# A change to a kernel

A Trainium2 kernel in raw Bass. Each change is traced through the code before it is run; then its result is given, and at the end why.

## The inputs

From the reference program:

~~~python
D_MODEL = 1024
BATCH = 1
SEQ = 512
DEPTH = 2
CHUNK = 64
N_META = 16
Q_BLOCK = 128
ROPE_THETA = 500000.0
NORM_EPS = 1e-6
POOL_WINDOWS = (2, 4, 8, 16)
POOL_GROUP = D_MODEL // 8
POOL_WIDTH = POOL_GROUP * len(POOL_WINDOWS)
DA_HEADS = 4
DA_DIM = 64
DA_VDIM = 2 * DA_DIM
DA_QK = DA_HEADS * 2 * DA_DIM
DA_WIDTH = DA_HEADS * DA_VDIM
DA_ROPE = DA_DIM // 4
DA_SUBLN_EPS = 1e-5
RW_HEAD = 64
RW_WIDTH = D_MODEL // 2
RW_HEADS = RW_WIDTH // RW_HEAD
RW_DECAY_LORA = 64
RW_A_LORA = 64
RW_GATE_LORA = 128
RW_SHIFT_WIDTH = 3 * RW_WIDTH + RW_DECAY_LORA + RW_A_LORA + RW_GATE_LORA
RW_SPLITS = (RW_WIDTH, 2 * RW_WIDTH, 3 * RW_WIDTH, 3 * RW_WIDTH + RW_DECAY_LORA,
             3 * RW_WIDTH + RW_DECAY_LORA + RW_A_LORA)
RW_GN_EPS = 64e-5
N_BRANCH = 3
BRANCH_WIDTH = 512
IN_PARTS = (POOL_WIDTH, DA_QK, DA_QK, DA_WIDTH, RW_SHIFT_WIDTH, N_BRANCH * D_MODEL)
IN_WIDTH = sum(IN_PARTS)
IN_SPLITS = tuple(int(s) for s in np.cumsum(IN_PARTS)[:-1])
D_FF = 2816
def setup_inputs(seed=0):
    out = dict(first_inputs(seed))
    for name, value in second_inputs(seed + 1).items():
        if name != "x":
            out[name + "_2"] = value
    return out
def setup_inputs(seed=0):
    import zlib
    import numpy as np
    out = dict(_drawn_inputs(seed))
    spreads = {}
    factors = {}
    for name, (base, spread) in spreads.items():
        noise = np.random.default_rng([zlib.crc32(name.encode()), seed]).standard_normal(out[name].shape)
        drawn = base * np.exp(spread * noise) if base else spread * noise
        out[name] = jnp.asarray(drawn.astype(out[name].dtype))
    for name, factor in factors.items():
        out[name] = (out[name] * factor).astype(out[name].dtype)
    return out
~~~

## The kernel

This version passes the check below. Parts that the changes do not touch are left out, as marked.

~~~python
import math
import numpy as np
import concourse.bass as bass
from concourse import mybir
from contextlib import ExitStack
F32 = mybir.dt.float32
F32R = mybir.dt.float32r
I32 = mybir.dt.int32
ALU = mybir.AluOpType
ACT = mybir.ActivationFunctionType
AX = mybir.AxisListType
MUL, ADD, SUB, MAX, MIN = ALU.mult, ALU.add, ALU.subtract, ALU.max, ALU.min
# ... lines 13 to 15 left out
FIRST = (0, 12)
# ... lines 17 to 19 left out
NB = 23
NEX = 16
MINB = NEX
FIXED = NEX - 1
MOVED = NB - FIXED
def col_plan():
    at, n = {}, 0
    def add(name, w):
        nonlocal n
        at[name] = n
        n += w
# ... lines 31 to 104 left out
class Signal:
    def __init__(self, sem, step=1):
        self.sem, self.step, self.n, self.at, self.known, self.left = sem, step, 0, {}, False, 0
    def done(self, key):
        step = self.step + self.left
        self.n, self.left = self.n + step, 0
        assert self.at.setdefault(key, self.n) == self.n, key
        return self.sem, step
    def skip(self, *keys):
        for key in keys:
            self.left += self.step
            assert self.at[key] == self.n + self.left, key
    def __getitem__(self, key):
        return self.sem, self.at[key] if self.known else self.at.get(key, 1)
class Awaits:
    def __init__(self, e, seen=()):
        self.e, self.seen = e, dict(seen)
    def wait_ge(self, sem, value):
        if self.seen.get(sem.name, 0) < value:
            self.seen[sem.name] = value
            self.e.wait_ge(sem, value)
class Counting:
# ... lines 127 to 135 left out
    Else = __enter__ = op
    def __exit__(self, *a):
        return False
class Banks:
# ... lines 140 to 143 left out
        self.by, self.next, self.lim = [None] * 8, 0, 8
# ... lines 145 to 154 left out
    def await_empty(self, w, b, n=1):
        for x in range(b, b + n):
            if self.by[x]:
                name, key = self.by[x]
                w.wait_ge(*self.s[name][key])
# ... lines 160 to 164 left out
        self.rows, self.index, self.n = [], {}, 0
    def restart(self):
        self.n = 0
    def use(self, key, pieces, ended, split=True, lo="lo_dve"):
# ... lines 169 to 191 left out
    def c(self, name):
        o, w = self.cat[name]
        return self.K[:, o:o + w]
# ... lines 195 to 217 left out
def high_parts(k, e, w, upto):
    while k.hi_at < min(upto, len(k.slabs.rows)):
        i = k.hi_at
        k.hi_at += 1
        if k.slabs.rows[i][1]:
            n, hs = k.slabs.size(i), k.slabs.rows[i][4]
            w.wait_ge(*k.s[f"w{i % NRING}"][i])
            last = k.slabs.before(i)
# ... lines 226 to 229 left out
def low_parts(k, e, w, name, upto):
    while k.lo_at[name] < min(upto, len(k.slabs.rows)):
        i = k.lo_at[name]
        k.lo_at[name] += 1
        if k.slabs.rows[i][1] and k.slabs.rows[i][2] == name:
            n, hs = k.slabs.size(i), k.slabs.rows[i][4]
            w.wait_ge(*k.s["hi"][i])
            e.tensor_tensor(k.ringR[:, i % NRING, 0:n], k.ring[:, i % NRING, 0:n],
                            k.highR[:, hs, 0:n].bitcast(F32), SUB).then_inc(*k.s[name].done(i))
# ... lines 239 to 251 left out
def project_beside(k, e, w, slabs, rhs, made, at, n=T, cut=False):
# ... lines 253 to 353 left out
def rms_dve(k, e, w, st, rs, high, key):
    s = k.s
    def scaled(q, name, cols):
# ... lines 357 to 365 left out
def scaled_result_dve(k, e, w, dst, b, made, done, n=T):
# ... lines 367 to 440 left out
    slabs, events = f.log[at]
# ... lines 442 to 494 left out
STEPS = [12, 4, 5, 6, 7, 0, 1, 2, 3, 8, 9, 10, 11, 13]
DECAY = -math.exp(-0.5)
def inputs_pe(k, e, w, l):
    s, banks = k.s, k.banks
    P, A, V = s["lin_pe"], s["lin_act"], s["lin_dve"]
# ... lines 500 to 521 left out
    slab = lambda i: k.slabs.use(("lin", l, i), [("w_in", (l,), 0, 8, (16 + STEPS[i]) * 128, 128)],
                                 ("lin_pe", (l, "in", i)) if i else ("ahead_pe", (("mix", l), 7)),
                                 lo="lo_pool" if 6 <= i <= 11 else "lo_dve")
    first, st = slab(0), ("mix", l)
# ... lines 526 to 531 left out
    slabs = [slab(1), slab(2)]
# ... lines 533 to 553 left out
    P, A, V = s["lin_pe"], s["lin_act"], s["lin_dve"]
# ... lines 555 to 597 left out
    P, A, V = s["lin_pe"], s["lin_act"], s["lin_dve"]
# ... lines 599 to 687 left out
def along(k, e, j, b, left, right, of, to, at=0):
# ... lines 689 to 698 left out
def core_pe(k, e, w, l, fill):
    s, banks = k.s, k.banks
    P, V, A = s["core_pe"], s["core_dve"], s["core_act"]
# ... lines 702 to 704 left out
    for j, (t0, n) in enumerate(TILES):
# ... lines 706 to 792 left out
        last = "R"
        if j:
# ... lines 795 to 807 left out
            last = "XX"
# ... lines 809 to 871 left out
    P, V, A = s["core_pe"], s["core_dve"], s["core_act"]
# ... lines 873 to 878 left out
        def turned(kind, dst, b):
            w.wait_ge(*P[key(("turn", kind))])
            e.copy(dst[0:n], k.PS[0:n, b, :].rearrange("p (q x) -> p q x", q=4)).then_inc(*A.done(key(("turned", kind))))
# ... lines 882 to 923 left out
    P, V, A = s["core_pe"], s["core_dve"], s["core_act"]
# ... lines 925 to 1074 left out
    s, banks = k.s, k.banks
    P, V, A = s["att_pe"], s["att_dve"], s["att_act"]
# ... lines 1077 to 1123 left out
    def turned(u):
        j, h = UNITS[u]
        n = TILES[j][1]
        banks.await_empty(w, 4, 2)
        w.wait_ge(*V[l, "ab", u])
        for kt in range(j + 1):
            k0, kn = TILES[kt]
            out = k.PS[0:kn, 5, 0:n] if kt == 0 else k.PS[0:kn, 4, (kt - 1) * 128:(kt - 1) * 128 + n]
            ins = e.transpose(out, k.AB[u % 2][0:n, k0:k0 + kn], k.c("id")[0:n, 0:n])
        ins.then_inc(*P.done((l, "turned", u)))
# ... lines 1134 to 1163 left out
    P, V, A = s["att_pe"], s["att_dve"], s["att_act"]
# ... lines 1165 to 1181 left out
    def turned(u):
        j, h = UNITS[u]
        n = TILES[j][1]
        w.wait_ge(*P[l, "turned", u])
        ins = e.copy(k.AT[u % 2][0:16, 0, 0:n], k.PS[0:16, 5, 0:n])
        if j:
            ins = e.copy(k.AT[u % 2][:, 1:j + 1, 0:n], k.PS[:, 4, 0:128 * j].rearrange("p (a t) -> p a t", a=j))
        ins.then_inc(*A.done((l, "at", u)))
# ... lines 1190 to 1232 left out
    for it in range(3):
# ... lines 1234 to 1239 left out
    P, V, A, G = s["att_pe"], s["att_dve"], s["att_act"], s["att_pool"]
# ... lines 1241 to 1364 left out
def merge_pe(k, e, w, l):
    s, banks = k.s, k.banks
# ... lines 1367 to 1377 left out
    slab = lambda m: k.slabs.use(("out", l, m), [("w_out", (l,), 0, 8, m * 128, 128)], ("out_pe", (l, m)))
    rhs = lambda q, a, ln: (k.MH[:, q, t0 + a:t0 + a + ln], k.MR[:, q, t0 + a:t0 + a + ln])
    first = [slab(0), slab(1)]
# ... lines 1381 to 1420 left out
def merge_dve(k, e, w, l):
    s, at = k.s, k.banks.at
    own, n_own = slice(FIRST[l], T), T - FIRST[l]
# ... lines 1424 to 1472 left out
    s, banks = k.s, k.banks
# ... lines 1474 to 1508 left out
def ffn_pe(k, e, w, l):
    s, banks = k.s, k.banks
    beside, rest = ada_steps(l)
    slab = lambda f, p: k.slabs.use(("up", l, f, p), [("ffn_up", (l,), 0, 8, (22 * p + f) * 128, 128)],
# ... lines 1513 to 1563 left out
def ffn_act(k, e, w, l):
    s, at = k.s, k.banks.at
    A = s["ffn_act"]
    own = slice(T - k.kept[l], T)
# ... lines 1568 to 1576 left out
    def part(f):
# ... lines 1578 to 1580 left out
        e.copy(k.gated(f)[0][:, own], k.HF[:, f, own]).then_inc(*s["part_act"].done((l, "hf", f)))
# ... lines 1582 to 1623 left out
def ffn_dve(k, e, w, l):
    s, at = k.s, k.banks.at
    V = s["ffn_dve"]
    n = k.kept[l]
    own = slice(T - n, T)
# ... lines 1629 to 1633 left out
    beside, rest = ada_steps(l)
    def part(f):
        w.wait_ge(*s["part_act"][l, "hf", f])
        high, low = k.gated(f)
        e.tensor_tensor(low[:, own], k.HF[:, f, own], high[:, own].bitcast(F32), SUB).then_inc(*s["part_dve"].done((l, "hf", f)))
    for f in range(NFF):
# ... lines 1640 to 1642 left out
        for p in range(2):
# ... lines 1644 to 1657 left out
            e.tensor_scalar(cv[:, own], r[:, 530 - n:530], tap(2), None, MUL).then_inc(*V.done((l, "tap", f, p, 2)))
# ... lines 1659 to 1669 left out
    e.tensor_tensor(k.HF[:, NFF - 1, own], cv[0][:, own], cv[1][:, own], MUL).then_inc(*V.done((l, "gated")))
# ... lines 1671 to 1699 left out
def ffn_pool(k, e, w, l):
# ... lines 1701 to 1703 left out
    for f in range(NFF - 1):
        w.wait_ge(*s["ffn_act"][l, "silu", f])
        w.wait_ge(*s["ffn_dve"][l, "tap", f, 1, 0])
        own = slice(T - k.kept[l], T)
        e.tensor_tensor(k.HF[:, f, own], k.CV[f % 2][0][:, own], k.CV[f % 2][1][:, own], MUL).then_inc(*s["ffn_pool"].done((l, f)))
NREF = 6
def weighted_dve(k, e, w, q):
    V = k.s["final_dve"]
# ... lines 1712 to 1734 left out
    A, V = k.s["final_act"], k.s["final_dve"]
# ... lines 1736 to 1761 left out
def final_pe(k, e, w):
    s, banks, one = k.s, k.banks, k.c("one")
    P, V, A = s["final_pe"], s["final_dve"], s["final_act"]
# ... lines 1765 to 1773 left out
    w.wait_ge(*V["last"])
# ... lines 1775 to 1787 left out
def final_act(k, e, w):
    s, at = k.s, k.banks.at
    P, V, A = s["final_pe"], s["final_dve"], s["final_act"]
# ... lines 1791 to 1796 left out
    for q in range(8):
        w.wait_ge(*V["scaled", q])
# ... lines 1799 to 1808 left out
def final_dve(k, e, w):
    s, at = k.s, k.banks.at
    P, V, A = s["final_pe"], s["final_dve"], s["final_act"]
# ... lines 1812 to 1814 left out
    e.scalar_tensor_tensor(out=k.FL7, in0=k.final_square(7), scalar=1e-5, in1=k.shifted_square(7), op0=MUL,
                           op1=ADD).then_inc(*V.done("last"))
# ... lines 1817 to 1821 left out
    def scaled(q):
# ... lines 1823 to 1825 left out
        e.scalar_tensor_tensor(out=k.UU2[:, q], in0=k.UU2[:, q], scalar=k.MOD[:, 8 + q:9 + q], in1=k.RS, op0=MUL,
                               op1=MUL).then_inc(*V.done(("scaled", q)))
# ... lines 1828 to 1846 left out
def zero_results(k, e, w):
# ... lines 1848 to 1852 left out
    for i in range(FIXED, NB):
        e.dma_start(k.ys[128 * i:128 * i + 128, :], zt).then_inc(*s["zero_results"].done("all" if i == NB - 1 else i))
def ln_pe(k, e, w, st, src, tmp, nt, made, first=0):
    sums_pe(k, e, w, st, src, nt, made, first)
    squares_pe(k, e, w, st, tmp, nt, first)
def sums_pe(k, e, w, st, src, nt, made, first=0):
    s, banks = k.s, k.banks
# ... lines 1860 to 1865 left out
def squares_pe(k, e, w, st, tmp, nt, first=0):
    s, banks = k.s, k.banks
# ... lines 1868 to 1872 left out
def ln_act(k, e, w, st, dst, tmp, rs, nt, width, scale, shift, func=ACT.Identity, after=None):
# ... lines 1874 to 1883 left out
    for q in range(nt):
        w.wait_ge(*s["ln_dve"][st, "scaled", q])
# ... lines 1886 to 1890 left out
def ln_dve(k, e, w, st, src, dst, rs, nt, width, after=None):
    s, at = k.s, k.banks.at
    V = s["ln_dve"]
# ... lines 1894 to 1899 left out
    for q in range(nt):
        e.tensor_tensor(dst(q), dst(q), rs, MUL).then_inc(*V.done((st, "scaled", q)))
# ... lines 1902 to 1907 left out
    A = k.s["ln_act"]
# ... lines 1909 to 1918 left out
    V = k.s["ln_dve"]
# ... lines 1920 to 1926 left out
    V = k.s["ln_dve"]
# ... lines 1928 to 1941 left out
def mixer_pe(k, e, w):
    s, banks = k.s, k.banks
    b = banks.place(w, "mod")
    w.wait_ge(*s["ada_dve"][47, "mod"])
    e.transpose(k.PS[0:48, b, 0:128], k.MOD, k.c("id")).then_inc(*s["row_pe"].done("mod"))
    banks.emptied_by(b, 1, "row_dve", "mod")
    slab = lambda m: k.slabs.use(("in2", m), [("w_in_2", (0,), 0, 8, m * 128, 128)], ("in2_pe", m))
    rhs = lambda q, a, n: (k.UHm[:, q, a:a + n], k.URm[:, q, a:a + n])
    slabs = [slab(m) for m in ORDER[0:3]]
# ... lines 1951 to 1961 left out
    P, V, A = s["hgrn_pe"], s["hgrn_dve"], s["hgrn_act"]
    chunk = lambda c: slice(128 * c, 128 * c + 128)
    for h in range(4):
        banks.await_empty(w, 4 + h)
# ... lines 1966 to 1972 left out
    for c in range(4):
        banks.await_empty(w, c)
# ... lines 1975 to 1978 left out
    def scores(lev):
        b, (kl, ql) = 4 + 2 * (lev % 2), k.level[lev % 3]
        banks.await_empty(w, b, 2)
# ... lines 1982 to 1988 left out
    def turned_keys(c):
        b = c % 2
        banks.await_empty(w, b)
# ... lines 1992 to 1996 left out
    def summed(c):
        b = 2 + c % 2
        banks.await_empty(w, b)
# ... lines 2000 to 2005 left out
    def from_state(c):
        w.wait_ge(*V["state", c])
        w.wait_ge(*V["qe"])
        for h in range(4):
            if c == 1:
                banks.await_empty(w, h)
# ... lines 2012 to 2031 left out
    for h in range(4):
        for c in range(4):
            ins = mm(e, k.PS[:, h, chunk(c)], k.VTm[:, c, chunk(h)], k.WK[h][:, chunk(c)], False, c == 3)
        ins.then_inc(*P.done(("gather", h)))
    banks.next = 4
# ... lines 2037 to 2045 left out
def out2_pe(k, e, w):
    s, banks = k.s, k.banks
    mixed = lambda q, i: tuple(x[:, 128 * i:128 * i + 128] for x in (k.GHm[:, q], k.lowm[q // 4][:, q % 4]))
    def turn(i):
        b = 4 + 2 * (i % 2)
        banks.await_empty(w, b, 2)
# ... lines 2052 to 2057 left out
    def slab(half, x):
        ended = ("slab", x) if half == 0 and x < 3 else ("z", half, 3)
# ... lines 2060 to 2066 left out
    for x in range(4):
# ... lines 2068 to 2071 left out
        for i in range(4):
            if x == 0:
                banks.await_empty(w, i)
# ... lines 2075 to 2078 left out
        if x < 3:
            ins.then_inc(*s["out2_pe"].done(("slab", x)))
# ... lines 2081 to 2085 left out
    slabs = [slab(1, x) for x in range(4)]
    for i in range(4):
        banks.await_empty(w, 4 + i)
# ... lines 2089 to 2093 left out
def mixer_act(k, e, w):
    s, at = k.s, k.banks.at
    A, V, P = s["hgrn_act"], s["hgrn_dve"], s["hgrn_pe"]
# ... lines 2097 to 2111 left out
        elif kind in (0, 3):
# ... lines 2113 to 2155 left out
    def turned(c):
        w.wait_ge(*P["KT", c])
        e.copy(k.KT2[:, c, :], k.PS[:, c % 2, :]).then_inc(*A.done(("KT", c)))
# ... lines 2159 to 2169 left out
    high_parts(k, e, w, k.slabs.index["out2", 4])
    for h in range(4):
        w.wait_ge(*P["gather", h])
# ... lines 2173 to 2193 left out
    for q in range(4):
        w.wait_ge(*s["ln_dve"]["conv", "scaled", q])
# ... lines 2196 to 2200 left out
    high_parts(k, e, w, k.slabs.index["out2", 7] + 1)
    for i in range(5):
        if i:
# ... lines 2204 to 2211 stand in the diff
    for part in range(2):
        w.wait_ge(*s["route_pe"]["turned", i])
        if i >= 2:
            w.wait_ge(*s["route_pe"]["router", i - 2])
        e.copy(k.uT[i % 2][:, 4 * part:4 * part + 4], k.PS[:, b + part, :].rearrange("p (q t) -> p q t", q=4)).then_inc(
            *s["route_act"].done(("turned", i, part)))
def mixer_dve(k, e, w):
    s, at = k.s, k.banks.at
    A, V, P, C = s["hgrn_act"], s["hgrn_dve"], s["hgrn_pe"], s["conv_dve"]
# ... lines 2221 to 2234 left out
    taps, ready, last = [0] * 4, 0, 0
    def conv(n):
        nonlocal last
        for _ in range(n):
            q = min(range(ready), key=lambda x: (taps[x] == 31, x == last, taps[x]))
# ... lines 2240 to 2251 left out
            last = q
# ... lines 2253 to 2302 left out
        elif kind in (1, 3):
# ... lines 2304 to 2321 left out
    for h in range(4):
        w.wait_ge(*P["scores", 7, h])
        e.tensor_tensor(k.WK[h].rearrange("p (c t) -> p c t", c=4), k.PS[:, 4 + h, :].rearrange("p (c t) -> p c t", c=4),
                        k.c("id").unsqueeze(1).broadcast_to([128, 4, 128]), MUL).then_inc(*V.done(("masked", 7, h)))
# ... lines 2326 to 2374 left out
    def own(i):
        b = 4 + 2 * (i % 2)
        w.wait_ge(*s["row_pe"]["x", i])
        w.wait_ge(*s["row_dve"]["bias"])
        w.wait_ge(*s["final_dve"]["columns"])
        e.scalar_tensor_tensor(out=k.z[i].rearrange("p (a t) -> p a t", a=2), in0=k.PS[:, b:b + 2, :],
                               scalar=k.fscale[:, i:i + 1],
                               in1=k.row["b_out"].rearrange("p (a t) -> p a t", a=2), op0=MUL, op1=ADD).then_inc(
            *s["row_dve"].done(("x", i)))
# ... lines 2384 to 2387 left out
    low_parts(k, e, w, "lo_dve", k.slabs.index["out2", 4])
    w.wait_ge(*s["row_a"]["ln1_b"])
    e.tensor_tensor(k.row["b_out"], k.row["b_out"], k.row["g1"], MUL).then_inc(*s["row_dve"].done("bias"))
    w.wait_ge(*s["ln_act"]["conv", "rstd"])
    for q in range(4):
        e.tensor_tensor(k.QF[:, q], k.QF[:, q], k.RS, MUL).then_inc(*N.done(("conv", "scaled", q)))
# ... lines 2394 to 2403 stand in the diff
        t, z = k.half[i % 2], k.z[i][:, cols]
        w.wait_ge(*s["out2_pe"]["z", half, i])
        if half or i >= 2:
            w.wait_ge(*(O["z", half, i - 2] if i >= 2 else O["z", 0, 2 + i]))
        e.tensor_tensor(t, k.PS[:, 4 * half + i, :], k.row["g1"][:, cols], MUL).then_inc(*O.done(("z", half, i, "scaled")))
        w.wait_ge(*O["z", half, i, "scaled"])
        w.wait_ge(*s["row_dve"]["x", i])
# ... lines 2411 to 2416 stand in the diff
            add(1, i)
            mean_dve(k, e, w, "ln1", i, ("first", "second"), O["z", 1, i])
        if i:
            w.wait_ge(*s["row_b"]["sh2"])
            w.wait_ge(*s["row_dve"]["x", 3])
            rows_dve(k, e, w, "mod2", i - 1, k.x1[i - 1], k.whole[1], k.u[i - 1], k.row["sc2"], k.row["sh2"])
        if i < 4:
            rows_dve(k, e, w, "ln1", i, k.z[i], k.whole[0], k.x1[i], k.row["ln1_g"], k.row["ln1_b"],
                     k.stat("mod2", "first", i))
            mean_dve(k, e, w, "mod2", i, ("first",), N["ln1", "out", i])
def mixer_pool(k, e, w):
    s = k.s
    w.wait_ge(*s["row_dve"]["mod"])
    e.dma_start(k.modrow, k.adab[0:48, 0:128]).then_inc(*s["row_mod"].done("mod"))
# ... lines 2431 to 2438 left out
    w.wait_ge(*s["row_mod"]["mod"])
    for name in ("g1", "b_out", "ln1_g", "ln1_b"):
        fetch(name, "row_a")
    for name in ("sc2", "sh2"):
        fetch(name, "row_b")
    fetch("g2", "row_d")
    for i in range(4):
        w.wait_ge(*s["ln_dve"]["mod2", "out", i])
        e.dma_start(k.ug[128 * i:128 * i + 128, :], k.u[i]).then_inc(*s["u_out"].done(i))
    w.wait_ge(*s["u_out"][3])
# ... lines 2449 to 2469 left out
def unread(k, e, b, n):
    for _ in range(n):
        mm(e, k.PS[:, b, 0:256], k.c("one"), k.c("hrs")[:, 0:256], True, True)
def routing_pe(k, e, w):
    s, banks = k.s, k.banks
# ... lines 2475 to 2485 stand in the diff
                              k.c("id"))
# ... lines 2487 to 2496 stand in the diff
    w.wait_ge(*s["route_dve"]["route", 5])
    unread(k, e, 5, 3)
# ... lines 2499 to 2506 left out
    def table():
        banks.await_empty(w, 6)
        for c in range(8):
            w.wait_ge(*s["route_dve"]["place", c // 4])
            ins = mm(e, k.PS[:, 6, 0:2 * NB], k.place[:, c], k.what[:, c], c == 0, c == 7)
# ... lines 2512 to 2514 left out
def first_rows_pe(k, e, w, table):
    k.banks.next = 2
    for part in range(2):
        b = k.banks.place(w, ("block rows", 0, part))
        if part == 0:
            unread(k, e, b, 4)
            w.wait_ge(*k.s["route_dve"]["slots"])
            unread(k, e, b, 4)
# ... lines 2523 to 2529 left out
        ins.then_inc(*k.s["moe_pe"].done((0, "rows", part)))
        k.banks.emptied_by(b, 1, "moe_dve", (0, "rows", part))
def routing_act(k, e, w):
    s = k.s
    w.wait_ge(*s["route_pe"]["router", 3])
    k.both = False
    e.activation(q1(k.R[0]), k.PS[:, 4, 0:64], ACT.Sigmoid).then_inc(*s["route_act"].done("sigmoid"))
def routing_dve(k, e, w):
    s = k.s
    R = k.R
# ... lines 2540 to 2544 left out
    own = lambda x: q2(x).unsqueeze(3).broadcast_to([128, 16, 4, 4])
# ... lines 2546 to 2552 left out
    pair, more, same = k.pairs
    t = step.after()
    e.tensor_tensor(pair, own(sb), other(sb), ADD).then_inc(*t)
    e.tensor_tensor(more, other(sb), own(sb), ALU.is_gt).then_inc(*step.on())
    e.tensor_tensor(same, other(sb), own(sb), ALU.is_equal).then_inc(*step.on())
# ... lines 2558 to 2563 left out
    e.tensor_tensor(more, more, same, ADD).then_inc(*step.on())
    t = step.after()
    e.tensor_reduce(gm, tiles4(best), AX.X, MAX).then_inc(*t)
    e.tensor_reduce(q2(rank), more, AX.X, ADD).then_inc(*step.on())
# ... lines 2568 to 2595 left out
    blocks, ci, first = k.r16[3:6]
# ... lines 2597 to 2632 left out
    e.tensor_tensor(k.past, wide(k.SL, NB + 1), starts.unsqueeze(1).broadcast_to([128, 8, NB + 1]), ALU.is_ge).then_inc(*t)
    t = step.after()
    e.tensor_reduce(k.nth, k.past, AX.X, ADD).then_inc(*t)
    e.tensor_tensor(k.within, k.past[:, :, 0:NB], k.past[:, :, 1:NB + 1], SUB).then_inc(*step.on())
    t = step.after()
    e.scalar_tensor_tensor(out=k.nth, in0=k.nth, scalar=-128.0, in1=k.SL, op0=MUL, op1=ADD).then_inc(*t)
    e.tensor_tensor(k.what[:, :, 0:NB], k.within, wide(names, NB), MUL).then_inc(*step.on())
    e.tensor_tensor(k.what[:, :, NB:2 * NB], k.within, wide(k.CS, NB), MUL).then_inc(*step.on())
# ... lines 2641 to 2647 left out
    e.tensor_copy(k.tok, k.PS[:, 6, 0:NB]).then_inc(*D.done("tokens"))
    e.tensor_copy(k.WS, k.PS[:, 6, NB:2 * NB]).then_inc(*D.done("weights"))
# ... lines 2650 to 2664 left out
    e.tensor_copy(k.idx, k.SL).then_inc(*D.done("index"))
# ... lines 2666 to 2670 left out
def expert_high(k, e, w, *which):
    for g in which:
        if g < 12 * NB:
            raw, _, high = expert_slab(k, g)
            w.wait_ge(*k.s[f"expert{g % NRAW}"][g])
            if g >= 12:
                w.wait_ge(*k.s["moe_pe"]["slab", g - 12])
            elif g < 2:
                w.wait_ge(*k.s["route_pe"]["router", 3])
            elif 3 <= g < 7:
                w.wait_ge(*k.s["ln_dve"]["mod2", "out", 3])
            elif g in (7, 10):
                w.wait_ge(*k.s["u_out"][3])
                w.wait_ge(*k.s["moe_pe"][0, "rows", 1])
            elif g == 11:
                w.wait_ge(*k.s["route_pe"]["table"])
            e.copy(high, raw).then_inc(*k.s["moe_act"].done(("high", g)))
def expert_low(k, e, w, *which):
    for g in which:
        if g < 12 * NB:
            raw, low, high = expert_slab(k, g)
            w.wait_ge(*k.s["moe_act"]["high", g])
            e.tensor_tensor(low, raw, high.bitcast(F32), SUB).then_inc(*k.s["moe_dve"].done(("low", g)))
def turn_pe(k, e, w, bk):
    k.banks.next = 2
    for part in range(2):
# ... lines 2697 to 2701 left out
        ins.then_inc(*k.s["moe_pe"].done((bk, "rows", part)))
# ... lines 2703 to 2706 left out
def turn_act(k, e, w, bk):
    for part in range(2):
        src, (high, low) = rows_of(k, bk, part)
        if bk >= 2:
            w.wait_ge(*k.s["moe_pe"]["slab", 12 * (bk - 2) + 7])
        w.wait_ge(*k.s["moe_pe"][bk, "rows", part])
        e.copy(high, src).then_inc(*k.s["moe_act"].done((bk, "rows", part)))
def turn_dve(k, e, w, bk):
    for part in range(2):
        src, (high, low) = rows_of(k, bk, part)
        w.wait_ge(*k.s["moe_act"][bk, "rows", part])
# ... lines 2718 to 2722 left out
def head_pe(k, e, w, bk):
    P, V = k.s["moe_pe"], k.s["moe_dve"]
    x = k.UB[bk % 2]
    g = 12 * bk
    k.banks.next = 0
    b = k.banks.place(w, ("gate", bk))
    for i in range(4):
# ... lines 2730 to 2734 left out
        ins.then_inc(*P.done(("slab", g + i)))
    k.banks.emptied_by(b, 1, "moe_act", (bk, "silu"))
def tail_pe(k, e, w, bk, more):
    s, banks = k.s, k.banks
    P, V = s["moe_pe"], s["moe_dve"]
# ... lines 2740 to 2757 left out
        banks.next = 1 - half
# ... lines 2759 to 2765 left out
    def down(q):
# ... lines 2767 to 2771 left out
        if q < 2:
            w.wait_ge(*s["moe_act"][bk, "turned", 0])
# ... lines 2774 to 2783 left out
        ins.then_inc(*P.done(("slab", g + 8 + q)))
# ... lines 2785 to 2787 left out
    for i in range(4):
        up(1, i).then_inc(*P.done(("slab", g + 4 + i)))
# ... lines 2790 to 2795 left out
def head_act(k, e, w, bk):
    s, at = k.s, k.banks.at
    P, V, A = s["moe_pe"], s["moe_dve"], s["moe_act"]
    g = 12 * bk
    if bk:
        w.wait_ge(*V[bk - 1, "out"])
        o = 128 * (bk - 1 if bk <= FIXED else bk)
        e.dma_start(k.ys[o:o + 128, :], k.YB).then_inc(*s["result"].done(bk - 1))
# ... lines 2804 to 2806 left out
    w.wait_ge(*P["slab", g + 3])
    k.both = False
    e.activation(k.SI, k.PS[:, at["gate", bk], :], ACT.Silu).then_inc(*A.done((bk, "silu")))
def tail_act(k, e, w, bk, more):
    s, at = k.s, k.banks.at
    P, A = s["moe_pe"], s["moe_act"]
    g = 12 * bk
    def turned(half):
        if bk:
            w.wait_ge(*P["slab", g - 1])
        w.wait_ge(*P[bk, "turned", half])
        e.copy(k.HTH if half else k.HT2,
               k.PS[:, at["product", bk, half], 0:256].rearrange("p (k t) -> p k t", k=2)).then_inc(
            *A.done((bk, "turned", half)))
    def ahead(*which):
        if more:
            expert_high(k, e, w, *which)
        elif bk + 1 < NB:
            A.skip(*[("high", x) for x in which])
    if more:
        turn_act(k, e, w, bk + 1)
    elif bk + 1 < NB:
        A.skip((bk + 1, "rows", 0), (bk + 1, "rows", 1))
# ... lines 2830 to 2833 left out
    if more:
        expert_high(k, e, w, g + 16, g + 17)
    if 1 <= bk <= 4:
        w.wait_ge(*s["ln_dve"]["mod2", "out", 3])
        e.activation(k.x1[bk - 1], k.x1[bk - 1], ACT.Identity, scale=ALPHA).then_inc(*A.done(("scaled", bk - 1)))
def last_places_dve(k, e, w):
    step = Chain(w, k.s["moe_dve"], "last places")
    beyond = k.r16[4][:, 15:16]
    places = k.colr("route", 140, 268)
    for x, place in ((k.tok, "tokens"), (k.WS, "weights")):
        w.wait_ge(*k.s["route_dve"][place])
        t = step.after()
        e.tensor_copy(k.kept_at[:, 0:MOVED], x[:, FIXED:NB]).then_inc(*t)
        t = step.after()
        if x is k.tok:
            w.wait_ge(*k.s["moe_pe"][0, "rows", 1])
# ... lines 2850 to 2854 left out
                               op0=ALU.is_lt, op1=MUL).then_inc(*t)
        e.tensor_scalar(k.late, k.c("bi"), beyond, k.kept_at[:, 0:1], ALU.is_equal, MUL).then_inc(*step.on())
# ... lines 2857 to 2862 stand in the diff
    expert_low(k, e, w, g + 6, g + 7, g + 10, g + 11)
def tail_dve(k, e, w, bk, more):
    s, at = k.s, k.banks.at
    P, V, A = s["moe_pe"], s["moe_dve"], s["moe_act"]
    g = 12 * bk
    def product(half):
# ... lines 2869 to 2872 left out
        w.wait_ge(*(P["slab", g + 7] if half else P[bk, "first half"]))
        e.tensor_tensor(k.HB[:, cols], k.PS[:, at["up2", bk, half], 0:256], k.SI[:, cols], MUL).then_inc(
            *V.done((bk, "product", half)))
    def turned():
        at_product = k.PS[:, at["product", bk, 1], 0:256].rearrange("p (k t) -> p k t", k=2)
        if bk:
            w.wait_ge(*P["slab", g - 1])
        w.wait_ge(*A[bk, "turned", 1])
        e.tensor_tensor(k.HTL, at_product, k.HTH.bitcast(F32), SUB).then_inc(*V.done((bk, "turned", 1)))
    def ahead(*which):
        if more:
# ... lines 2884 to 2899 stand in the diff
        last_places_dve(k, e, w)
    if bk:
        w.wait_ge(*s["result"][bk - 1])
# ... lines 2903 to 2909 stand in the diff
def fetch_rows(k, e, w, bk):
    w.wait_ge(*k.s["moe_pe"][bk - 1, "rows", 1])
    if bk == FIXED:
        w.wait_ge(*k.s["moe_dve"][k.moved_at])
    e.indirect_dma_start(k.GG, None, k.ug, bass.IndirectOffsetOnAxis(ap=k.tok[:, bk:bk + 1], axis=0)).then_inc(
        *k.s["rows"].done(bk))
def slab_free(k, w, g):
    s = k.s
    if g >= NRAW:
        w.wait_ge(*s["moe_pe"]["slab", g - NRAW])
    elif g < 4:
        w.wait_ge(*s["ln_pe"]["conv", 3])
    elif g < 7:
        w.wait_ge(*s["out2_pe"]["z", 1, 3])
    elif g < 10:
        w.wait_ge(*s["out2_dve"]["z", 1, 3])
    elif g < 14:
# ... lines 2927 to 2929 left out
def fetch_slabs(k, e, w, bk):
# ... lines 2931 to 2933 left out
    for i in range(12):
# ... lines 2935 to 2939 left out
        else:
            src = k.wmoe[i // 4, bass.ds(at, 1)].rearrange("a p n -> (a p) n")
        e.dma_start(expert_slab(k, g)[0], src[:, cols]).then_inc(*s[f"expert{g % NRAW}"].done(g))
def blocks(k, e, w, own, head, tail):
    for bk in range(MINB - 1):
        head(k, e, w, bk)
        tail(k, e, w, bk, True)
    head(k, e, w, MINB - 1)
    w.wait_ge(*k.s["route_dve"]["count"])
    used = e.value_load(k.nblk[0:1, 0:1], min_val=MINB, max_val=NB)
    def rest(bk):
        before, by = k.s[own].n, list(k.banks.by)
        with e.If(used > bk):
            inner = Awaits(e)
            tail(k, e, inner, bk - 1, True)
            head(k, e, inner, bk)
            if bk + 1 < NB:
                rest(bk + 1)
            else:
                tail(k, e, inner, bk, False)
        with e.Else():
# ... lines 2961 to 2966 stand in the diff
        if bk == 3:
            w.wait_ge(*k.s["u_out"][3])
            for i, name in ((3, "ln2_g"), (4, "ln2_b")):
                e.dma_start(k.row[name], k.rowsin[i].unsqueeze(0).broadcast_to([128, 1024])).then_inc(
# ... lines 2971 to 2979 stand in the diff
        if bk == FIXED:
            w.wait_ge(*s["route_dve"]["experts"])
        fetch_slabs(k, e, w, bk)
    w.wait_ge(*s["route_dve"]["count"])
    used = e.value_load(k.nblk[0:1, 0:1], min_val=MINB, max_val=NB)
# ... lines 2985 to 2993 stand in the diff
    s = k.s
    def add(i, mat, x, first=False, last=False):
        for half in range(2):
# ... lines 2997 to 3009 stand in the diff
    for i in range(4):
        if i % 2:
# ... lines 3012 to 3017 left out
                *A.done(("ln2", "mean", i)))
        rows_act(k, e, w, "ln2", i, k.GB[i][1], A if i % 2 else k.s["ln_dve"])
# ... lines 3020 to 3031 stand in the diff
    def normed(i):
        out = k.GB[i][0]
# ... lines 3034 to 3042 left out
    normed(0)
    summed(2)
# ... lines 3045 to 3061 stand in the diff
        nonlocal at
        step(k, e, w, l, at)
        at += 1
    return fill
def program_pe(k, e):
    w, s = Awaits(e), k.s
    w.wait_ge(*s["one"]["all"])
# ... lines 3069 to 3080 left out
        k.banks.lim = 6
# ... lines 3082 to 3085 left out
        k.banks.lim = 8
# ... lines 3087 to 3091 left out
    blocks(k, e, w, "moe_pe", head_pe, tail_pe)
    combine_pe(k, e, w)
def program_act(k, e):
    w, s = Awaits(e), k.s
    for l in range(2):
# ... lines 3097 to 3099 left out
        w.wait_ge(*s["cols"]["all"])
# ... lines 3101 to 3117 left out
def program_dve(k, e):
    w, s = Awaits(e), k.s
    for value, x in k.eps.items():
        e.memset(x, value).then_inc(*s["consts"].done(value))
    for l in range(2):
        k.fill_at["dve"] = 0
        fill = follow(fill_dve, k, e, w, l)
        w.wait_ge(*s["cols"]["all"])
# ... lines 3126 to 3144 left out
def program_pool(k, e):
    w, s = Awaits(e), k.s
    w.wait_ge(*s["x3"]["all"])
    w.wait_ge(*s["cols"]["all"])
    w.wait_ge(*s["load"]["cst"])
    for l in range(2):
        fill = follow(lambda k, e, w, l, at: low_parts(k, e, w, "lo_pool", k.fill[l].log[at][0] + AHEAD - 1),
                      k, e, w, l)
        low_parts(k, e, w, "lo_pool", k.slabs.index["lin", l, 13] + AHEAD)
# ... lines 3154 to 3158 left out
            fill()
        merge_pool(k, e, w, l)
        ffn_pool(k, e, w, l)
# ... lines 3162 to 3168 stand in the diff
    for i in range(4):
        c = slice(2 * T * i, 2 * T * i + 2 * T)
        e.dma_start(k.Xf[:, c], k.xin[:, c]).then_inc(*s[f"x{i}"].done("all"))
        if i == 0:
            e.dma_start(k.COLS, k.cols).then_inc(*s["cols"].done("all"))
# ... lines 3174 to 3198 left out
SIGNALS = ("consts", "ahead_pe", "rms_pe", "rms_act", "rms_dve", "part_act", "part_dve", "hi", "lo_dve", "lo_pool", "gate_pe", "gate_act",
           "pool_pe", "pool_act", "pool_dve", "zero_pool", "lin_pe", "lin_act", "lin_dve",
           "core_pe", "core_act", "core_dve", "core_pool", "post_pe", "post_act",
           "post_dve", "att_pe", "att_act", "att_dve", "att_pool", "merge_pe", "merge_dve", "merge_pool", "out_pe",
           "out_dve", "up_pe", "down_pe", "down_dve", "ffn_act", "ffn_dve", "ffn_pool", "ada_pe", "ada_dve", "ln_pe",
           "ln_act", "ln_dve", "in2_pe", "in2_act", "in2_dve", "conv_dve", "hgrn_pe", "hgrn_act", "hgrn_dve",
# ... lines 3205 to 3211 stand in the diff
    k.cat, nk = const_plan()
    k.cols_at, ncol = col_plan()
# ... lines 3214 to 3218 left out
    k.idx = ctx.enter_context(nc.sbuf_tensor("IDXI", [128, 8], I32))[:, :]
    k.nblk = ctx.enter_context(nc.sbuf_tensor("NBI", [128, 1], I32))[:, :]
    k.tok = ctx.enter_context(nc.sbuf_tensor("TOKI", [128, NB], I32))[:, :]
# ... lines 3222 to 3225 left out
    ctx.enter_context(nc.sbuf_tensor("MEM", [128, 16 * T + nb + 29600 + 16], F32))
# ... lines 3227 to 3232 left out
    ring, A = at("RING", F32, rg, nb), at("ARENA", F32, ar, 29600)
# ... lines 3234 to 3252 left out
    k.scaled = {"mix": lambda q: before_core[:, q], "ffn": lambda q: k.H[:, q]}
# ... lines 3254 to 3326 left out
    k.x1, k.u = [[x[:, 1024 * i:1024 * i + 1024] for i in range(4)] for x in (k.Xf, k.Hf)]
# ... lines 3328 to 3337 left out
    k.CS, k.SL, k.nth, k.WS = buf(8), buf(8), buf(8), buf(NB)
    past = buf(8 * NB + 8)
    k.past, k.within = tiles(past), tiles(buf(8 * NB))
    k.kept_at, k.early, k.late = [past[:, 16 * i:16 * i + n] for i, n in enumerate((MOVED + 1, MOVED, MOVED))]
    k.what, k.place = tiles(buf(16 * NB)), tiles(A[:, 3976:5000])
# ... lines 3343 to 3349 left out
    k.WH = [at(f"WH{i}", F32R, ar + a, 1024) for i, a in enumerate((13312, 14336, 15360, 20600, 21624, 22648, 23672))]
    k.WH += [at("HXG", F32R, 8 * T + 2048, 1024), None, None, at("HXH", F32R, 8 * T + 3072, 1024), parts["HX"]]
# ... lines 3352 to 3357 stand in the diff
    k.HT2 = tiles(ring[:, 7680:7936], 2)
    k.HTH, k.HTL = [tiles(at(name, F32R, rg + a, 256), 2) for name, a in (("HTH", 7936), ("HTL", 8192))]
    dram = lambda name, shape: nc.dram_tensor(name, shape, F32).ap()
    k.gates, k.xkeep = dram("gates", [48, 128, T]), dram("xkeep", [128, 8 * T])
    k.ug, k.ys = dram("ug", [512, 1024]), dram("ys", [NB * 128, 1024])
    k.modrow = dram("modrow", [48, 128])
def start_over(k):
# ... lines 3365 to 3369 left out
    k.hi_at, k.lo_at, k.gate_open = 0, {"lo_dve": 0, "lo_pool": 0}, False
# ... lines 3371 to 3378 left out
        k.slabs, k.banks = Slabs(), Banks(k.s)
# ... lines 3380 to 3426 left out
        for name, idx, k0, nk, c0, ncol in pieces:
# ... lines 3428 to 3437 left out
        parts.append(np.concatenate(cut, axis=1).reshape(-1))
# ... lines 3439 to 3459 left out
    rows = dr("rows", (5, 1024), "ExternalInput")
    outp = dr("outp", (512, 1024), "ExternalOutput")
    slabs = build(nc, xin, cin, kin, kin2, wm, rows, outp)
# ... lines 3463 to 3466 left out
~~~

## The check

Each version is built for the chip and then run in the instruction-level simulator with its race detector on. The run must end, and the outputs must be finite and agree with the reference within bounds. A version can fail by a data race, a semaphore race, a deadlock, NaN or inf, wrong values, a read of memory that it has not written, or a refusal by the build. The simulator fills memory that was never written with NaN and refuses most reads of bytes that still belong to an earlier tile.

## Change 1, to the kernel above

~~~diff
--- before.py
+++ after.py
@@ -2204,8 +2204,11 @@
             rows_act(k, e, w, "mod2", i - 1, k.x1[i - 1])
         if i < 4:
             rows_act(k, e, w, "ln1", i, k.z[i])
-        if i:
-            turned_act(k, e, w, i - 1)
+        if 2 <= i < 4:
+            turned_act(k, e, w, i - 2)
+        if i == 3:
+            turned_act(k, e, w, 2)
+    turned_act(k, e, w, 3)
 def turned_act(k, e, w, i):
     s = k.s
     b = 2 * (i % 2)
@@ -2394,10 +2397,10 @@
     own(0)
     for q in range(4, 8):
         low(q)
-    for i in range(1, 4):
+    for i in range(1, 3):
         own(i)
         low_parts(k, e, w, "lo_dve", k.slabs.index["out2", 4 + i])
-    low_parts(k, e, w, "lo_dve", k.slabs.index["out2", 7] + 1)
+    low_parts(k, e, w, "lo_dve", k.slabs.index["out2", 7])
     O = s["out2_dve"]
     def add(half, i):
         cols = slice(512 * half, 512 * half + 512)
@@ -2411,6 +2414,9 @@
         e.scalar_tensor_tensor(out=z, in0=t, scalar=k.fshift[:, i:i + 1], in1=z, op0=ADD, op1=ADD,
                                accum_out=k.stat("ln1", ("first", "second")[half], i)).then_inc(*O.done(("z", half, i)))
     for i in range(4):
+        if i == 3:
+            low_parts(k, e, w, "lo_dve", k.slabs.index["out2", 7] + 1)
+            own(3)
         add(0, i)
     for i in range(5):
         if i < 4:
@@ -2475,11 +2481,9 @@
     rw = k.colr("router_w_2", 0, 128).rearrange("p (k e) -> p k e", k=8)
     w.wait_ge(*s["load"]["cst2"])
     banks.await_empty(w, 4)
-    for i in range(4):
+    def turned(i):
         b = 2 * (i % 2)
         banks.await_empty(w, b, 2)
-        if i:
-            unread(k, e, b, 3)
         w.wait_ge(*s["ln_dve"]["mod2", "out", i])
         for q in range(8):
             ins = e.transpose(k.PS[:, b + q // 4, (q % 4) * 128:(q % 4) * 128 + 128], k.u[i][:, 128 * q:128 * q + 128],
@@ -2487,10 +2491,21 @@
         ins.then_inc(*s["route_pe"].done(("turned", i)))
         banks.emptied_by(b, 1, "route_act", ("turned", i, 0))
         banks.emptied_by(b + 1, 1, "route_act", ("turned", i, 1))
+    def router(i):
         for q in range(8):
             w.wait_ge(*s["route_act"]["turned", i, q // 4])
             ins = mm(e, k.PS[:, 4, 16 * i:16 * i + 16], k.uT[i % 2][:, q], rw[:, q, :], q == 0, q == 7)
         ins.then_inc(*s["route_pe"].done(("router", i)))
+    turned(0)
+    turned(1)
+    router(0)
+    banks.await_empty(w, 0)
+    unread(k, e, 0, 8)
+    turned(2)
+    router(1)
+    router(2)
+    turned(3)
+    router(3)
     banks.emptied_by(4, 1, "route_act", "sigmoid")
     banks.await_empty(w, 5)
     unread(k, e, 5, 5)
@@ -2857,6 +2872,13 @@
         t = step.after()
         e.tensor_tensor(x[:, FIXED:NB], k.early, k.late, ADD).then_inc(*t)
     k.moved_at = step.ends()
+def gathered_dve(k, e, w, i, n):
+    s = k.s
+    w.wait_ge(*s["moe_act"]["scaled", i])
+    w.wait_ge(*s[f"gather{i}{n}"]["all"])
+    if n:
+        w.wait_ge(*s["sum_dve"]["gathered", i, 0])
+    e.tensor_tensor(k.x1[i], k.x1[i], k.got[i][n], ADD).then_inc(*s["sum_dve"].done(("gathered", i, n)))
 def head_dve(k, e, w, bk):
     g = 12 * bk
     w.wait_ge(*k.s["row_d"]["g2"])
@@ -2884,16 +2906,25 @@
             expert_low(k, e, w, *which)
         elif bk + 1 < NB:
             V.skip(*[("low", x) for x in which])
+    def gathered(*which):
+        if not more:
+            for i, n in which:
+                gathered_dve(k, e, w, i, n)
     if more:
         turn_dve(k, e, w, bk + 1)
-    elif bk + 1 < NB:
-        V.skip((bk + 1, "rows", 0), (bk + 1, "rows", 1))
+    else:
+        s["sum_dve"].n = s["ended"].n = 0
+        if bk + 1 < NB:
+            V.skip((bk + 1, "rows", 0), (bk + 1, "rows", 1))
     ahead(g + 12)
     product(0)
+    gathered((0, 0))
     ahead(g + 13)
     product(1)
+    gathered((0, 1))
     ahead(g + 14)
     turned()
+    gathered((1, 0), (1, 1), (2, 0))
     if more:
         expert_low(k, e, w, g + 15, g + 16, g + 17)
     if bk == 2:
@@ -2903,7 +2934,6 @@
     if bk >= FIXED:
         w.wait_ge(*V[k.moved_at])
     w.wait_ge(*P["slab", g + 11])
-    s["ended"].n = 0
     e.scalar_tensor_tensor(out=two(k.YB), in0=k.PS[:, at["down2", bk]:at["down2", bk] + 2, :],
                            scalar=k.WS[:, bk:bk + 1], in1=two(k.row["g2"]), op0=MUL, op1=MUL).then_inc(
         *(V.done((bk, "out")) if more else s["ended"].done("all")))
@@ -2961,6 +2991,22 @@
             k.s[own].n, k.banks.by = before, by
             tail(k, e, Awaits(e), bk - 1, False)
     rest(MINB)
+def gathers_pool(k, e, w, last):
+    s = k.s
+    g = 12 * last
+    for i in range(4):
+        for n in range(2):
+            s[f"gather{i}{n}"].n = 0
+            if (i, n) == (0, 0):
+                w.wait_ge(*s["moe_pe"]["slab", g + 3])
+                w.wait_ge(*s["result"][last - 1])
+            elif (i, n) == (2, 0):
+                w.wait_ge(*s["moe_pe"][last, "rows", 1])
+            elif i >= 2:
+                w.wait_ge(*s["moe_pe"]["slab", g + 2 * i + n - 1])
+            c = 4 * n + i
+            e.indirect_dma_start(k.got[i][n], None, k.ys, bass.IndirectOffsetOnAxis(ap=k.idx[:, c:c + 1], axis=0)).then_inc(
+                *s[f"gather{i}{n}"].done("all"))
 def blocks_pool(k, e, w):
     for bk in range(1, MINB):
         fetch_rows(k, e, w, bk)
@@ -2971,9 +3017,16 @@
                     *k.s["row_c"].done(name))
     w.wait_ge(*k.s["route_dve"]["count"])
     used = e.value_load(k.nblk[0:1, 0:1], min_val=MINB, max_val=NB)
-    for bk in range(MINB, NB):
+    def rest(bk):
         with e.If(used > bk):
             fetch_rows(k, e, Awaits(e), bk)
+            if bk + 1 < NB:
+                rest(bk + 1)
+            else:
+                gathers_pool(k, e, Awaits(e), bk)
+        with e.Else():
+            gathers_pool(k, e, Awaits(e), bk - 1)
+    rest(MINB)
 def blocks_sp(k, e, w):
     s = k.s
     for bk in range(MINB):
@@ -2985,9 +3038,6 @@
     for bk in range(MINB, NB):
         with e.If(used > bk):
             fetch_slabs(k, e, Awaits(e), bk)
-        with e.Else():
-            e.wait_ge(*s["result"][bk - 2])
-            e.sem_inc(s["result"].sem, 16)
 def two(x):
     return x.rearrange("p (a t) -> p a t", a=2)
 def combine_pe(k, e, w):
@@ -2997,13 +3047,15 @@
             ins = mm(e, k.PS[:, k.banks.at["token sum", i] + half, :], mat, x[:, 512 * half:512 * half + 512], first, last)
         return ins
     k.banks.at.update({("token sum", i): 2 * i for i in range(4)})
-    w.wait_ge(*s["gather1"][1])
+    w.wait_ge(*s["sum_dve"]["gathered", 1, 1])
     add(1, k.c("id"), k.x1[1], first=True)
     w.wait_ge(*s["ended"]["all"])
     for i in range(4):
         if i == 3:
-            w.wait_ge(*s["gather3"][3])
             add(3, k.c("id"), k.x1[3], first=True)
+            for n in range(2):
+                w.wait_ge(*s[f"gather3{n}"]["all"])
+                add(3, k.c("id"), k.got[3][n])
         add(i, k.hot[:, i], k.YB, first=i % 2 == 0, last=True).then_inc(*s["sum_pe"].done(i))
 def combine_act(k, e, w):
     A = k.s["ln_act"]
@@ -3020,12 +3072,13 @@
 def combine_dve(k, e, w):
     s = k.s
     V = s["sum_dve"]
+    gathered_dve(k, e, w, 2, 1)
     w.wait_ge(*s["row_c"]["ln2_b"])
     def summed(i):
         if i % 2 == 0:
             b = k.banks.at["token sum", i]
             w.wait_ge(*s["sum_pe"][i])
-            w.wait_ge(*s[f"gather{i}"][i])
+            w.wait_ge(*V["gathered", i, 1])
             e.scalar_tensor_tensor(out=two(k.GB[i][1]), in0=k.PS[:, b:b + 2, :], scalar=1.0, in1=two(k.x1[i]), op0=MUL,
                                    op1=ADD, accum_out=k.stat("ln2", "first", i)).then_inc(*V.done(i))
             mean_dve(k, e, w, "ln2", i, ("first",), V[i])
@@ -3045,17 +3098,6 @@
     normed(1)
     normed(2)
     normed(3)
-def combine_pool(k, e, w):
-    s = k.s
-    w.wait_ge(*s["result"][NB - 2])
-    w.wait_ge(*s["moe_act"]["scaled", 3])
-    for n in range(2):
-        for i in range(4):
-            c = 4 * n + i
-            if n:
-                w.wait_ge(*s[f"gather{i}"][i, "first"])
-            e.indirect_dma_start(k.x1[i], None, k.ys, bass.IndirectOffsetOnAxis(ap=k.idx[:, c:c + 1], axis=0),
-                                 compute_op=ADD).then_inc(*s[f"gather{i}"].done(i if n else (i, "first")))
 def follow(step, k, e, w, l):
     at = 0
     def fill():
@@ -3162,7 +3204,6 @@
     mixer_pool(k, e, w)
     w.wait_ge(*s["route_dve"]["tokens"])
     blocks_pool(k, e, w)
-    combine_pool(k, e, w)
 def program_sp(k, e):
     w, s = Awaits(e), k.s
     e.dma_start(k.K[:, 0:384], k.cst[:, 0:384]).then_inc(*s["one"].done("all"))
@@ -3205,7 +3246,7 @@
            "row_pe", "row_dve", "out2_pe", "out2_dve", "route_pe", "route_act", "route_dve", "moe_pe", "moe_act",
            "moe_dve", "final_pe", "final_act", "final_dve", "sum_dve", "sum_pe", "ended")
 TRANSFERS = ("load", "one", "cols", "x0", "x1", "x2", "x3", "gate_out0", "gate_out1", "regate0", "regate1", "regate2", "zero_results", "kept",
-             "reload", "row_mod", "row_a", "row_b", "row_c", "row_d", "u_out", "gather0", "gather1", "gather2", "gather3",
+             "reload", "row_mod", "row_a", "row_b", "row_c", "row_d", "u_out", *(f"gather{i}{n}" for i in range(4) for n in range(2)),
              "rows", "result", "out",
              *(f"expert{i}" for i in range(NRAW)), "w0", "w1", "w2", "w3", "w4")
 def memory(nc, ctx, k):
@@ -3352,6 +3393,8 @@
     k.GB = [(k.WL[2 * i], k.WL[2 * i + 1]) for i in range(4)]
     k.YB = ring[:, 5120:6144]
     k.GG = ring[:, 0:1024]
+    WHF = [A[:, a:a + 1024] for a in (13312, 14336, 15360, 20600, 21624, 22648, 23672)]
+    k.got = [(WHF[0], WHF[1]), (WHF[2], WHF[3]), (k.GG, WHF[4]), (WHF[5], WHF[6])]
     UBR = at("UBR", F32R, rg + 1024, 4096)
     k.UB = [[tiles(UBR[:, 2048 * i + 1024 * x:2048 * i + 1024 * x + 1024]) for x in range(2)] for i in range(2)]
     k.HB, k.SI = ring[:, 7168:7680], ring[:, 8704:9216]
~~~

### Trace

1. Hunks in order.
- mixer_act: the `turned_act` calls move (0 at i=2; 1 and 2 at i=3; 3 after the loop).
- mixer_dve: `own(3)` and the low part of slab out2 7 move behind `add(0, 2)`; the preceding bound shrinks by one.
- routing_pe: split into `turned`/`router`, with 8 unread matmuls into bank 0.
- gathered_dve is new: x1 += got, on `sum_dve`.
- tail_dve: five gathered adds when `not more`; `sum_dve.n` and `ended.n` are reset.
- gathers_pool is new: eight plain gathers on eight semaphores.
- blocks_pool: nested If/Else. blocks_sp: the `result` padding goes.
- combine_pe/dve: new waits, two more matmul pairs. combine_pool is removed.
- memory: `WHF` and `k.got`.

2. Can ACT and PE deadlock around the router? PE order: turned 0, 1, router 0, unread, turned 2, router 1, router 2, turned 3, router 3. ACT at i=2 does `rows_act(mod2, 1)`, ln1 2, turned 0; PE turned 0 needs only mod2 out 0, from DVE's trip i=1. ACT at i=3 does mod2 2, ln1 3, turned 1, turned 2. Turned 2 needs PE turned 2, which waits `ln_dve["mod2", "out", 2]`. DVE produces that at i=3 by `rows_dve(..., i - 1, ...)`, before its ln1 3. Its input from ACT is the mod2 2 step, queued ahead of ACT's turned 2. ACT turned 2 also wants router 0, which precedes PE turned 2. ACT then reaches i=4 for mod2 3, whose mean comes from DVE i=3. Turned 3 wants router 1, already ahead of PE turned 3. No cycle.

3. Banks and uT there. Turned 2 reuses banks 0 and 1 after `await_empty(w, b, 2)`, which names route_act turned 0 parts 0 and 1. The unread matmuls write bank 0 only after `banks.await_empty(w, 0)`, hence after ACT's part 0 copy. Turned 3 waits on turned 1's copies for banks 2 and 3. uT[0] is overwritten by turned 2 only after router 0, and uT[1] by turned 3 only after router 1. Bank 4 holds four router groups in columns 16i. Each finishes before the next one's first matmul clears bits, so no partial sum is lost.

4. Does moving `own(3)` starve PE? own(3) reads banks 6, 7. Turn 3 needs those emptied by own(1), which remains earlier. add(0, 0..2) wait on `out2_pe["z", 0, i]`, which use banks 0-3 and half 0 slabs, whose lows end at index out2 4, before the loop. The second half's use of banks 6 and 7 awaits its recorded emptier. DVE reaches own(3) without any half 1 result, and add(0, 3) comes after it and waits `row_dve["x", 3]`. The order of `row_dve` and `lo_dve` increments does not change. Lines 2060-2093 are partly left out, so where PE calls `turn(3)` is not visible. Even so, its needs are met before half 1.

5. Which bytes do the gathers write, and are they free? Highs are reused after 12 slabs (`slab, g - 12`), so WH[j] belongs to slab g+j of the last block.
- (0,0): WHF[0], after slab g+3; (0,1), (1,0), (1,1) take WH 1..3 behind the same wait. Slabs g..g+3 end in head_pe.
- (2,0): GG, after `[last, "rows", 1]`, the transposes that read GG.
- (2,1): WHF[4], index g+2*2+1-1 = g+4. Correct.
- (3,0): WHF[5], g+5. (3,1): WHF[6], g+6. Correct.

PE's slab needs both high and low, so DVE's reading of the high is finished too. With `more` false, ACT skips the next highs, so no later high rewrites WH. WHF[6] ends at 24696, inside 29600.

6. Is ys complete? `result[last-1]` is issued in head_act(last). Earlier results are ordered, since tail_dve waits `result[bk-1]` before rewriting YB. The last block's rows never go to ys; `k.hot` and YB bring them in. idx is written by DVE before the V out that ACT waited on, so the chain covers it. Does removing SP's `sem_inc` leave a waiter short? Its printed users were the removed `result[NB - 2]` wait and the removed `result[bk - 2]` waits of the same SP branch; tail waits use bk-1 of executed blocks. The zero fill of ys rows 15 and up must also precede the gathers. Its waiter is in left-out lines; the old gather named only `result` too, though SP's increment could have carried an order. This remains the least closed place.

7. Semaphore values. In tail_dve `not more`, sum_dve restarts at 0: (0,0)=1, (0,1)=2, (1,0)=3, (1,1)=4, (2,0)=5. Every alternative branch repeats those values, so the setdefault assertion holds, and combine_dve continues with (2,1)=6. `ended.n = 0` moves earlier but stays before its done. Each gather semaphore has `n = 0` before its one done and is used by one DMA, so the warning of the Trainium skill's page "DMA: Bandwidth & Descriptors" about two DMAs sharing a semaphore does not bite. Outer `w` never saw sum_dve, and inner Awaits are fresh.

8. Can the last tail hang? gathered (0,0) sits after product(0); the gather needs slab g+3 and result[last-1], neither of which needs product(0). (1,*) and (2,0) need nothing later on DVE. (2,1), (3,*) wait for up slabs that precede the downs. The scaled waits refer to ACT's bk 1..4, always executed. Same-engine read-after-write on x1[i] is guarded by `sum_dve["gathered", i, 0]`. The operands are fp32 in SBUF, legal for the Vector engine.

9. combine_pe. It reads x1[1] after gathered (1,1) = 4. The bank 2, 3 write follows DVE's `turned()`, as before. x1[3] has no direct wait, but PE has waited on far later moe_act events than scaled 3, which ACT completes in order. Then got[3][0] and got[3][1] are each waited for. The group in banks 6, 7: x1 first, two adds, hot last. The sum has the same terms. combine_dve `summed(2)` waits gathered (2,1); summed(0) waits (0,1), both issued earlier.

10. Pool nesting. used=16: Else of rest(16) runs gathers with last=15. used=18: fetch 16, 17, then the Else of bk=18 gives last=17. used=23: the innermost uses 22. Exactly one set runs. GG from fetch_rows(last) is protected by the rows wait.

11. Weighing: every printed wait matches its buffer. The riskiest new access is the gather into WHF[4..6] during the last tail, closed by `w.wait_ge(*s["moe_pe"]["slab", g + 2 * i + n - 1])`. The remaining doubt is the ordering of the ys zero fill and other hidden lines. A pass is expected; a data race would be the next likeliest.

Verdict before the run: it passes the check (chance of passing: 80 in 100).

### Result

The version passed the check. It also gave the right result on a Trainium2 chip.

## Why change 1 passed

A near version failed with a semaphore race:

~~~text
SemaphoreRace: DVE (I-33798) waits for semaphore $190 s_gather0 >= 16, which can be met by Pool (I-34608) (incremented it to 16) and also by Pool (I-34611) (incremented it to 32): on hardware the wait may pass after either.
~~~

From that version to this one:

~~~diff
--- before.py
+++ after.py
@@ -2876,5 +2876,5 @@
     s = k.s
     w.wait_ge(*s["moe_act"]["scaled", i])
-    w.wait_ge(*s[f"gather{i}"][i, n])
+    w.wait_ge(*s[f"gather{i}{n}"]["all"])
     if n:
         w.wait_ge(*s["sum_dve"]["gathered", i, 0])
@@ -2996,6 +2996,6 @@
     g = 12 * last
     for i in range(4):
-        s[f"gather{i}"].n = 0
         for n in range(2):
+            s[f"gather{i}{n}"].n = 0
             if (i, n) == (0, 0):
                 w.wait_ge(*s["moe_pe"]["slab", g + 3])
@@ -3007,5 +3007,5 @@
             c = 4 * n + i
             e.indirect_dma_start(k.got[i][n], None, k.ys, bass.IndirectOffsetOnAxis(ap=k.idx[:, c:c + 1], axis=0)).then_inc(
-                *s[f"gather{i}"].done((i, n)))
+                *s[f"gather{i}{n}"].done("all"))
 def blocks_pool(k, e, w):
     for bk in range(1, MINB):
@@ -3055,5 +3055,5 @@
             add(3, k.c("id"), k.x1[3], first=True)
             for n in range(2):
-                w.wait_ge(*s["gather3"][3, n])
+                w.wait_ge(*s[f"gather3{n}"]["all"])
                 add(3, k.c("id"), k.got[3][n])
         add(i, k.hot[:, i], k.YB, first=i % 2 == 0, last=True).then_inc(*s["sum_pe"].done(i))
@@ -3247,5 +3247,5 @@
            "moe_dve", "final_pe", "final_act", "final_dve", "sum_dve", "sum_pe", "ended")
 TRANSFERS = ("load", "one", "cols", "x0", "x1", "x2", "x3", "gate_out0", "gate_out1", "regate0", "regate1", "regate2", "zero_results", "kept",
-             "reload", "row_mod", "row_a", "row_b", "row_c", "row_d", "u_out", "gather0", "gather1", "gather2", "gather3",
+             "reload", "row_mod", "row_a", "row_b", "row_c", "row_d", "u_out", *(f"gather{i}{n}" for i in range(4) for n in range(2)),
              "rows", "result", "out",
              *(f"expert{i}" for i in range(NRAW)), "w0", "w1", "w2", "w3", "w4")
~~~

The easiest place to break was completion tracking for two gathers in flight for one token tile. `gathers_pool` issues `(i, 0)` and `(i, 1)` with no wait on the first one's completion between them, while `gathered_dve` (for tile 3, `combine_pe`) awaits and consumes them separately. The line that keeps this right is `w.wait_ge(*s[f"gather{i}{n}"]["all"])`, paired with `.done("all")` on the same per-pair semaphore. Each executed branch puts one DMA on each semaphore, so 16 can only mean that gather has landed.

The near version shared `gather{i}` between both halves. Its message names `s_gather0 >= 16`, met by Pool (I-34608) reaching 16 or Pool (I-34611) reaching 32. These are the gathers for `(0, 0)` and `(0, 1)`, the only two increments of that semaphore in an executed branch, and the DVE wait is the one in `gathered_dve` for `n` equal to 0. DVE could then add `k.got[0][0]` before all its bytes arrived. The skill page on DMA gives the rule: each gather's increments come from engines that finish independently, so two DMAs in flight that are awaited separately need separate semaphores; the message states the checker's form of it.

The removed `combine_pool` could share one, because `w.wait_ge(*s[f"gather{i}"][i, "first"])` stood before every second gather. Buffer reuse is held by the waits on slabs g+3 to g+6 and on `[last, "rows", 1]`.

The trace in hindsight. The forecast was right. Step 7 decided it: one DMA per gather semaphore, with the DMA page's warning applied. Step 5 closed the other real risk, the reused buffers.
Step 6 is false in "the old gather named only `result` too": `combine_pool` also waited `s["moe_act"]["scaled", 3]`. It is also false in "ys rows 15 and up": the zero fill begins at block 15, row 128 × 15 = 1920.
Step 6 left the order of the zero fill against the gathers open on left-out lines; the clean race-detector run settles it for the simulator. Step 4 left the place of PE's turn 3 unseen; the completed run settles that no deadlock arose.

To carry over. When a serial pair of DMAs is changed so that both can be in flight and each is awaited separately, check that each has its own completion semaphore, and that each new destination waits for the last reader of its old bytes.
